# A change to a kernel

A Trainium2 kernel in raw Bass. Each change is traced through the code before it is run; then its result is given, and at the end why.

## The inputs

From the reference program:

~~~python
D_MODEL = 1024
BATCH = 1
SEQ = 1024
DEPTH = 2
N_MEM = 256
EPS = 1e-6
CHUNK = 64
CONV_W = 4
GLA_HEADS = 4
GLA_DK = 64
GLA_DV = 128
GLA_KEY = GLA_HEADS * GLA_DK
GLA_VAL = GLA_HEADS * GLA_DV
GLA_GATE_RANK = 16
GLA_GATE_NORM = 16.0
LRU_WIDTH = D_MODEL // 2
LRU_BLOCKS = 4
LRU_BLOCK = LRU_WIDTH // LRU_BLOCKS
LRU_C = 8.0
AB_IN = 2 * GLA_KEY + 2 * GLA_VAL + GLA_GATE_RANK + 2 * LRU_WIDTH
AB_MIX = GLA_VAL + LRU_WIDTH
GDN_HEADS = 8
GDN_DK = 128
GDN_DV = 128
GDN_KEY = GDN_HEADS * GDN_DK
GDN_VAL = GDN_HEADS * GDN_DV
GDN_CONV_CH = 2 * GDN_KEY + GDN_VAL
GDN_IN = GDN_CONV_CH + GDN_VAL + 2 * GDN_HEADS
XA_HEADS = 4
XA_DH = D_MODEL // XA_HEADS
D_FF = 4 * D_MODEL
N_EVEN = (DEPTH + 1) // 2
N_ODD = DEPTH // 2
kernel_name = "hybrid_gla_rglru_gdn_memxattn_block"
F32 = jnp.float32
~~~

The reference program's inputs, by name, type and shape:

~~~text
x: float32 [1, 1024, 1024]
mem: float32 [1, 256, 1024]
mix_pre_g: float32 [2, 1024]
mix_post_g: float32 [2, 1024]
ab_w_in: float32 [1, 1024, 2576]
gla_gk_w2: float32 [1, 16, 256]
gla_gk_b: float32 [1, 256]
gla_norm_g: float32 [1, 128]
lru_conv_w: float32 [1, 4, 512]
lru_conv_b: float32 [1, 512]
lru_w_a: float32 [1, 4, 128, 128]
lru_b_a: float32 [1, 512]
lru_w_x: float32 [1, 4, 128, 128]
lru_b_x: float32 [1, 512]
lru_lambda: float32 [1, 512]
ab_w_out: float32 [1, 1024, 1024]
gdn_w_in: float32 [1, 1024, 4112]
gdn_conv_w: float32 [1, 4, 3072]
gdn_a_log: float32 [1, 8]
gdn_dt_bias: float32 [1, 8]
gdn_norm_g: float32 [1, 128]
gdn_w_out: float32 [1, 1024, 1024]
xa_pre_g: float32 [2, 1024]
xa_mem_g: float32 [2, 1024]
xa_post_g: float32 [2, 1024]
xa_w_q: float32 [2, 1024, 1024]
xa_w_kv: float32 [2, 1024, 2048]
xa_w_o: float32 [2, 1024, 1024]
mlp_pre_g: float32 [2, 1024]
mlp_post_g: float32 [2, 1024]
mlp_w1: float32 [2, 1024, 4096]
mlp_w2: float32 [2, 4096, 1024]
~~~

## The kernel

This version passes the check below. Parts that the changes do not touch are left out, as marked.

~~~python
from contextlib import ExitStack
import concourse.bass as bass
from concourse import mybir
F32 = mybir.dt.float32
F32R = mybir.dt.float32r
U8 = mybir.dt.uint8
ALU = mybir.AluOpType
ACT = mybir.ActivationFunctionType
AX_X = mybir.AxisListType.X
ds = bass.ds
P = 128
D = 1024
SEQ = 1024
KT = D // P
HALF = 512
# ... lines 16 to 18 left out
LEVELS = 7
# ... lines 20 to 44 left out
class Steps:
    AHEAD = 2
    def __init__(self, sem, names):
        self.sem, self.names, self.next, self.left_out = sem, names.split(), 0, 0
    def credit(self, eng):
        self.eng = eng
        eng.sem_inc(self.sem, self.AHEAD * len(self.names))
    def at(self, name, i=0):
        return (i + self.AHEAD) * len(self.names) + (self.names.index(name) + 1)
    def done(self, ins, name, i=None):
        assert self.names[self.next] == name, (self.names[self.next], name)
        self.next = (self.next + 1) % len(self.names)
        ins.then_inc(self.sem, 1 + self.left_out)
        self.left_out = 0
        if i is not None:
            self.eng.wait_ge(self.sem, self.at(name, i))
    def leave_out(self, name):
        assert self.names[self.next] == name, (self.names[self.next], name)
        self.next = (self.next + 1) % len(self.names)
        self.left_out += 1
class Chain:
    def __init__(self, eng, sem):
        self.eng, self.sem, self.base, self.k = eng, sem, 0, 0
# ... lines 68 to 87 left out
        self.slot, self.prev, self.nth, self.after, self.lag = [], [], [], [], []
        self.at, self.by_hand, self.until = {}, set(), {}
# ... lines 90 to 129 left out
        plan.at[name] = (len(plan.slot), len(plan.banks))
# ... lines 131 to 144 left out
        plan.after[n] = plan.pair(6) if k == 2 else plan.unit(2)
# ... lines 146 to 211 left out
def build(nc, xT, memT, wstream, lru_w, gk_w2, pvec_in, consts_in, masks_in, outT):
# ... lines 213 to 215 left out
    with ExitStack() as ctx:
        def place(name, offset, shape, dt):
            return nc.alloc_sbuf_tensor_at(name, shape, dt, offset=base + offset)
        def sem(name):
            return ctx.enter_context(nc.semaphore(name))
# ... lines 221 to 233 left out
        sq = place("sq", 128800, [P, HALF], F32)
# ... lines 235 to 265 left out
        def tile(buf, t):
            return flat(buf[:, ds(t, 1), :])
        def part(t, hl):
            return act[:, ds(t, 1), hl, :].rearrange("p a n -> p (a n)")
        def bank(b, n=1):
            return flat(ps[:, b:b + n, :])
        def out_of(u):
            return bank(plan.banks[u][0], len(plan.banks[u]))
        E = [slice(e * HALF, (e + 1) * HALF) for e in range(2)]
        def uh(t, e):
            return unit(t)[:, E[e]]
        def hh(t, e):
            return hres[:, t, E[e]]
        def ph(t, hl, e):
            return act[:, t, hl, E[e]]
        def col(name, k=0):
            return pvec[:, ds(k + COL[name], 1)]
        def values_of(i):
            first, hl = (spare[:, :, E[0]], vsplit[:, :, E[0]]) if i < 4 else (vsplit[:, :, E[0]], vsplit[:, :, E[1]])
            return first, hl
        def over(ap, n):
            return ap.unsqueeze(2).to_broadcast([P, ap.shape[1], n])
        def every(ap, n):
            return ap.unsqueeze(1).to_broadcast([P, n, ap.shape[1]])
        SQ, SSQ, RSTD = 16, 18, 19
        w_in = [sem(f"w_in{s}") for s in range(4)]
        w_hi = sem("w_hi")
        w_split = sem("w_split")
        unit_done = sem("unit_done")
        evac = sem("evac")
        const_in, mask_in, x_in, m_in, lruw_in = (sem(f"{k}_in") for k in ("const", "mask", "x", "m", "lruw"))
        x_tile_in = [sem(f"x_tile{t}_in") for t in range(KT)]
        cols_in, cols_set = sem("cols_in"), sem("cols_set")
        act_chain, dve_chain = sem("act_chain"), sem("dve_chain")
        act_waits, dve_waits, pe_waits = sem("act_waits"), sem("dve_waits"), sem("pe_waits")
        first_sq, first_used = sem("first_sq"), sem("first_used")
        sq_done, sq_used = sem("sq_done"), sem("sq_used")
        stat_done, rstd_ready = sem("stat_done"), sem("rstd_ready")
        normed_done = sem("normed_done")
        hi_ready, act_ready = sem("hi_ready"), sem("act_ready")
        h_new = sem("h_new")
        mem_sq, mem_ssq, mem_stat, mem_rstd = sem("mem_sq"), sem("mem_ssq"), sem("mem_stat"), sem("mem_rstd")
        mem_n, mem_hi, mem_ready = sem("mem_n"), sem("mem_hi"), sem("mem_ready")
        vt_done, v_ready = sem("vt_done"), sem("v_ready")
        xa_s, xa_t, xa_v, xa_max, xa_exp, xa_norm, xa_pt, xa_o = (
            sem(f"xa_{k}") for k in ("scores", "transposed", "weighted", "max", "exp", "norm", "pt", "out"))
        xa_vhi, xa_vlo, xa_plo = sem("xa_v_hi"), sem("xa_v_lo"), sem("xa_pt_lo")
        hid_hi, hid_ready = sem("hid_hi"), sem("hid_ready")
        hid_val, t_raw, t_copy, t_hi = sem("hid_val"), sem("t_raw"), sem("t_copy"), sem("t_hi")
        w_sum, x_sum, x_hi, x_split = sem("w_sum"), sem("x_sum"), sem("x_hi"), sem("x_split")
        h_saved, h_back = sem("h_saved"), sem("h_back")
        gate_ready = sem("gate_ready")
        lru_conv, lru_lam, lru_in = sem("lru_conv"), sem("lru_lam"), sem("lru_in")
        lam_exp, lru_decay, lru_gain, lru_root, lru_y = (sem("lam_exp"), sem("lru_decay"), sem("lru_gain"),
                                                         sem("lru_root"), sem("lru_y"))
        gk_log, gk_part, gk_cum = sem("gk_log"), sem("gk_part"), sem("gk_cum")
        gla_zero = sem("gla_zero")
        gprep = Steps(sem("gla_prep"), "a b")
        gpool = Steps(sem("gla_pool"), "a b")
        gexp = Steps(sem("gla_exp"), "a b")
        gqd = Steps(sem("gla_query_decay"), "q")
        gsel = Steps(sem("gla_select"), "L0 L1 L2 L3 q")
        gstate = Steps(sem("gla_state"), "S")
        gev = Steps(sem("gla_evac"), "tr")
        gout = Steps(sem("gla_out"), "o")
        gpe = Steps(sem("gla_pe"), "L0 L1 L2 tr L3")
        gfin = Steps(sem("gla_fin_pe"), "o s")
        sig_ready, sig_done = sem("sig_ready"), sem("sig_done")
        o_sq, o_stat, o_rstd, o_n, o_gated = (sem(f"o_{k}") for k in ("sq", "stat", "rstd", "n", "gated"))
        lru_hi, lru_ready = sem("lru_hi"), sem("lru_ready")
        conv_done, silu_done = sem("conv_done"), sem("silu_done")
        z_used = sem("z_used")
        stored = [sem("stored0"), sem("stored1")]
        loaded = [[sem(f"loaded_{k}{g}") for k in "qkvz"] for g in range(2)]
        ba_t, ba_copy, ba_sig, ba_x, ba_exp, ba_g, ba_cum, ba_done = (
            sem("ba_t"), sem("ba_copy"), sem("ba_sig"), sem("ba_x"), sem("ba_exp"), sem("ba_g"), sem("ba_cum"),
            sem("ba_done"))
        inv = range(LEVELS - 1)
        gdn_first, z_sig, z_gated = sem("gdn_first"), sem("z_sig"), sem("z_gated")
        ppe = [Steps(sem(f"gdn_prep_pe{g}"), "kt qt grow g vt z qk " + " ".join(f"q{n} t{n} x{n}" for n in inv))
# ... lines 346 to 352 stand in the diff
        ppool = [Steps(sem(f"gdn_prep_pool{g}"), "LT qg kd") for g in range(2)]
        pdve = [Steps(sem(f"gdn_prep_dve{g}"), "m sc mn vb z at " + " ".join(f"z{n}" for n in inv)) for g in range(2)]
        fdve = [Steps(sem(f"gdn_fin_dve{g}"), "r st sv s ss") for g in range(2)]
        odve = [Steps(sem(f"gdn_out_dve{g}"), "o2 res lo") for g in range(2)]
        out_done = sem("out_done")
        HEADS = [(0, 0), (1, 0), (0, 1), (1, 1), (2, 0), (3, 0), (2, 1), (3, 1)]
        READY = {"mix0": 0, "out0": KT, "xq0": 2 * KT, "xo0": 4 * KT, "mlp0": 5 * KT, "mix1": 7 * KT, "xq1": 9 * KT,
                 "xo1": 11 * KT, "mlp1": 12 * KT}
        POST_A, POST_B, PRE_A, PRE_B = 2, 3, 4, 5
        def norm_no(b, which):
            return 4 * b + which
        def added(b, which):
            first = {POST_A: 7 if b in (2, 5) else 10, POST_B: 14, PRE_A: 21, PRE_B: 28}
            return 28 * b + first[which]
        def in_lin(first, *shape):
            n = 1
            for k in shape:
                n *= k
            names = "abc"[:len(shape)]
            return lin[:, first:first + n].rearrange(f"p ({' '.join(names)}) -> p {' '.join(names)}",
                                                     **dict(zip(names, shape)))
        HI0, HI_G = 2 * 2 * MLP_T + 6 * SEVEN_G, 6
        RDY0 = 2 * 2 * MLP_T + SEVEN_B * SEVEN_G
        def slot_loads(layer, n):
            n1 = plan.at[f"mlp{layer}.1"][0]
            return 16 * [plan.slot[m] for m in range(n1, n1 + 2 * MLP_T)].count(plan.slot[n])
        def quarter(buf, o, kh):
            v = buf[:].rearrange("p (o k j n) -> p o k j n", o=2, k=2, j=2)
            return v[:, o, :, kh, :]
        def pairs_of(ap):
            return ap.rearrange("p (k n) -> p k n", k=2)
        W2, W4 = 2 * CH, 4 * CH
        gla = {
            "E": [in_lin(j * 8 * W2, 8, 2, CH) for j in range(2)],
            "QE": [in_lin(18 * W2 + j * W2, 2, CH) for j in range(2)],
            "AT": [in_lin(20 * W2 + j * W4, 4, CH) for j in range(2)],
            "ktok": in_lin(20 * W2 + 2 * W4, 2, CH),
            "vtok": in_lin(21 * W2 + 2 * W4, 4, CH),
            "S": in_lin(21 * W2 + 3 * W4, 4, P),
            "sig": unit(18)[:, 0:HALF],
            "eq": bank(5)[:, W2:2 * W2].rearrange("p (h n) -> p h n", h=2),
            "decay": [small[:, 308 + 2 * j:310 + 2 * j].unsqueeze(2) for j in range(4)],
        }
        gs = [{name: small[:, 192 + 48 * g + 4 * k:196 + 48 * g + 4 * k] for k, name in
               enumerate(("rk", "sq", "g", "bt", "brk", "egt", "nb", "nbeg", "egs", "oss", "ro", "eq"))} for g in range(2)]
        def halves(ap, level):
            half = CH >> (level + 1)
            v = ap.rearrange("p h (n s t) -> p h n s t", s=2, t=half)
            return v[:, :, :, 0, :], v[:, :, :, 1, :]
        T64 = [(slice(64 * t, 64 * t + 64), slice(64 * t, 64 * t + 64)) for t in range(2)]
        Xc = unit(12)[:, 0:HALF].rearrange("p (m n) -> p m n", m=GDN_H // 2)
        Zc = unit(12)[:, HALF:SEQ].rearrange("p (h n) -> p h n", h=GDN_H)
        own = sq[:, 256:320]
        Qc = [sq[:, P * g:P * g + P].rearrange("p (t m n) -> p t m n", t=2, m=2) for g in range(2)]
        Qt = [sq[:, P * g:P * g + P].rearrange("p (m n) -> p m n", m=2) for g in range(2)]
        H = [range(4 * g, 4 * g + 4) for g in range(2)]
        def hd(t, g):
            return heads(t)[:, 4 * g:4 * g + 4, :]
        def un(t, g):
            return unit(t)[:, E[g]]
        def gb(g, k):
            return bank(4 * (1 - g) + k)
        def last_column(t, g):
            return hd(t, g)[:, :, CH - 1:CH].rearrange("p h o -> p (h o)")
        def upper(ap, lv):
            half = CH >> (lv + 1)
            return ap.rearrange("p h (n s t) -> p h n s t", s=2, t=half)[:, :, :, 1, :]
        def gdn_slots(link, slot, per, last_store=None):
            slot((0, 0), None, None, (1, 0))
            slot((1, 0), None, (0, 0), (0, 1))
            if last_store:
                last_store()
            def body(i):
                slot((0, i + 1), (0, i), (1, i), (1, i + 1))
                slot((1, i + 1), (1, i), (0, i + 1), (0, i + 2))
            link.loop(NCH - 2, per, body)
            slot((0, NCH - 1), (0, NCH - 2), (1, NCH - 2), (1, NCH - 1))
            slot((1, NCH - 1), (1, NCH - 2), (0, NCH - 1), None)
        block = ctx.enter_context(nc.Block())
        @block.sync
# ... lines 433 to 466 left out
        def _(pool):
# ... lines 468 to 498 left out
            def gdn(p, g):
                pool.wait_ge(pact[g].sem, pact[g].at("E", p))
# ... lines 501 to 503 left out
                pool.wait_ge(pact[g].sem, pact[g].at("kc", p))
# ... lines 505 to 535 left out
        def _(eng):
            A = nc.scalar.activation
            link = Chain(eng, act_chain)
            count = {"sq": 0, "split": 0}
# ... lines 540 to 560 left out
            def square(src, e, first):
                if first:
                    A(uh(SSQ, e), src, ACT.Square).then_inc(sq_done, 1)
                else:
                    eng.wait_ge(sq_used, count["sq"])
                    count["sq"] += 1
                    A(sq[:], src, ACT.Square).then_inc(sq_done, 1)
# ... lines 568 to 580 left out
            def pre_square(b, t, e):
# ... lines 582 to 584 left out
                else:
                    if t > 2:
                        eng.wait_ge(sq_used, count["sq"] - 1)
                    count["sq"] += 1
# ... lines 589 to 834 left out
            def mixer0():
# ... lines 836 to 894 left out
                    eng.wait_ge(gstate.sem, gstate.at("S", c - 1))
# ... lines 896 to 900 left out
                def output(c):
# ... lines 902 to 904 left out
                    A(sq[:], bank(6), ACT.Square).then_inc(o_sq, 1)
                def output_rms(c):
                    eng.wait_ge(o_stat, c + 1)
                    link(A(sq[:], bank(6), ACT.Ln, scale=1.0 / P, bias=eps_col))
                    A(bank(6), sq[:], ACT.Exp, scale=-0.5).then_inc(o_rstd, 1)
# ... lines 910 to 953 left out
            def mixer1():
# ... lines 955 to 959 left out
                def store(kind, h, s):
                    eng.dma_start(qkvz[kind, ds(h, 1), :, :].rearrange("h p n -> (h p) n"),
                                  unit(2 + s)).then_inc(stored[s], 16)
                def body(h, i=0):
                    u = u0 + 1 + 4 * (h - 1)
                    def silu(k, s, nth):
                        eng.wait_ge(conv_done, 3 * i + (3 * h + k + 1))
                        eng.wait_ge(stored[s], 32 * i + (32 * h + 16 * nth + 16))
                        A(unit(2 + s), unit(4 + k), ACT.Silu).then_inc(silu_done, 1)
                        eng.wait_ge(silu_done, 3 * i + (3 * h + k + 1 + 3))
                        store(k, i + h, s)
                    if h == GDN_H - 1:
                        silu(0, 0, 0)
                        silu(1, 1, 0)
                        return
                    if h:
                        splits(u + 1, 16 * i)
                    silu(0, 0, 0)
                    if h:
                        splits(u + 2, 16 * i)
                    silu(1, 1, 0)
                    if h:
                        splits(u + 3, 16 * i)
                    silu(2, 1, 1)
                    if h:
                        splits(u + 4, 16 * i)
                    eng.wait_ge(stored[0], 32 * i + (32 * h + 32))
                    eng.wait_ge(evac, 4 * i + (u + 4 if h else u0))
                    A(unit(2), unit(8), ACT.Silu).then_inc(z_used, 1)
                    eng.wait_ge(z_used, i + (h + 2))
                    store(3, i + h, 0)
                for u in range(u0 - 4, u0 + 2):
                    splits(u)
                body(0)
                eng.wait_ge(ba_copy, 1)
                beta = small[:, 64:128].rearrange("p (c h) -> p c h", c=NCH)
                ba = unit(9)[:, 0:128].rearrange("p (c k) -> p c k", c=NCH)
                A(beta, ba[:, :, 0:GDN_H], ACT.Sigmoid).then_inc(ba_sig, 1)
                eng.wait_ge(ba_x, 1)
                A(unit(9)[:, 192:256], unit(9)[:, 128:192], ACT.Abs).then_inc(ba_sig, 1)
                eng.wait_ge(ba_sig, 2)
                A(unit(9)[:, 192:256], unit(9)[:, 192:256], ACT.Exp, scale=-1.0)
                A(unit(9)[:, 256:264], pvec[:, COL["gdn_a_log"]:COL["gdn_a_log"] + 8], ACT.Exp).then_inc(ba_exp, 1)
                body(1)
                link.loop(GDN_H - 3, 0, lambda i: body(2, i))
                count["split"] += 4 * (GDN_H - 4)
                body(7)
                all_stored = 16 + 32 * GDN_H
                def load(kind, g, c):
                    eng.dma_start(hd(kind, g), qkvz[kind, 4 * g:4 * g + 4, :, ds(c * CH, CH)].rearrange("h p n -> p h n")) \
                        .then_inc(loaded[g][kind], 16)
                def loads(g, p):
                    eng.wait_ge(pdve[g].sem, pdve[g].at("at", p - 1))
                    eng.wait_ge(ppool[g].sem, ppool[g].at("qg", p - 1))
                    eng.wait_ge(fpe[g].sem, fpe[g].at("ks", p - 1))
                    for kind in (1, 0, 2):
                        load(kind, g, p)
                def key_squares(g, p):
                    eng.wait_ge(pdve[g].sem, pdve[g].at("sc", p - 1))
                    eng.wait_ge(ppe[g].sem, ppe[g].at("kt", p))
                    for k in range(4):
                        A(hd(14, g)[:, k, :], gb(g, 1)[:, k * P:(k + 1) * P], ACT.Square,
                          accum_out=gs[g]["rk"][:, k:k + 1])
                    eng.wait_ge(ppool[g].sem, ppool[g].at("kd", p - 1))
                    pact[g].done(A(un(7, g), gb(g, 1), ACT.Copy), "kc", p)
                def query_squares(g, p):
                    eng.wait_ge(fdve[g].sem, fdve[g].at("sv", p - 1))
                    eng.wait_ge(ppe[g].sem, ppe[g].at("qt", p))
                    for k in range(4):
                        last = A(hd(8, g)[:, k, :], gb(g, 2)[:, k * P:(k + 1) * P], ACT.Square,
                                 accum_out=gs[g]["sq"][:, k:k + 1])
                    pact[g].done(last, "sq")
                def norms(g, p):
                    link(A(gs[g]["rk"], gs[g]["rk"], ACT.Ln, bias=eps_col))
                    pact[g].done(A(gs[g]["rk"], gs[g]["rk"], ACT.Exp, scale=-0.5), "rk")
                def state_decay(g, p):
                    eng.wait_ge(fdve[g].sem, fdve[g].at("sv", p - 1))
                    eng.wait_ge(ppool[g].sem, ppool[g].at("qg", p - 1))
                    eng.wait_ge(pdve[g].sem, pdve[g].at("m", p))
                    pact[g].done(A(un(4, g), gb(g, 0), ACT.Exp), "eg")
# ... lines 1040 to 1045 stand in the diff
                    fact[g].done(A(un(16, g), gb(g, 3), ACT.Copy), "vn")
                def output_squares(g, c):
                    eng.wait_ge(fpe[g].sem, fpe[g].at("o", c))
                    for k in range(4):
                        last = A(hd(14, g)[:, k, :], gb(g, 3)[:, k * P:(k + 1) * P], ACT.Square,
                                 accum_out=gs[g]["oss"][:, k:k + 1])
                    fact[g].done(last, "osq")
                def output_rms(g, c):
                    eng.wait_ge(fdve[g].sem, fdve[g].at("ss", c))
                    link(A(gs[g]["ro"], gs[g]["oss"], ACT.Ln))
                    oact[g].done(A(gs[g]["ro"], gs[g]["ro"], ACT.Exp, scale=-0.5), "ro")
                def result_hi(g, c):
                    eng.wait_ge(odve[g].sem, odve[g].at("res", c))
                    met()
                    oact[g].done(A(act[:, 4 * g:4 * g + 4, 0, ds(c * CH, CH)], hd(19, g), ACT.Copy), "hi")
                def level(g, p, n):
                    eng.wait_ge(ppe[g].sem, ppe[g].at(f"q{n}", p))
                    if n == LEVELS - 2:
                        copy = A(Qt[g], gb(g, 0)[:, 0:P].rearrange("p (m n) -> p m n", m=2), ACT.Copy)
                    else:
                        copy = A(Qc[g], ps[:, 4 * (1 - g):4 * (1 - g) + 2, 0:64].rearrange("p t (m n) -> p t m n", m=2), ACT.Copy)
                    pact[g].done(copy, f"q{n}")
                    eng.wait_ge(ppe[g].sem, ppe[g].at(f"t{n}", p))
                    pact[g].done(A(Xc[:, 2 * g:2 * g + 2, :], gb(g, 2)[:, 0:2 * P].rearrange("p (m n) -> p m n", m=2),
                                   ACT.Copy), f"t{n}")
                def diagonal(g, p):
                    for r, at in T64:
                        copy = A(heads(13)[r, 4 * g:4 * g + 4, at], Zc[r, 4 * g:4 * g + 4, :], ACT.Copy)
                    pact[g].done(copy, "zd")
                def last_values():
                    eng.wait_ge(conv_done, 3 * GDN_H)
                    eng.wait_ge(stored[1], all_stored - 16)
                    A(unit(3), unit(11), ACT.Silu).then_inc(silu_done, 1)
                    eng.wait_ge(silu_done, 3 * GDN_H + 3)
                    store(2, GDN_H - 1, 1)
                def last_gate(k):
                    e, raw, sig = k % 2, uh(19, k % 2), uh(3, k % 2)
                    if k < 2:
                        eng.wait_ge(evac, u0 + 29)
                        link(A(sig, raw, ACT.Exp, scale=-1.0))
                    elif k < 4:
                        link(A(sig, sig, ACT.Ln, bias=one_col))
                    else:
                        A(sig, sig, ACT.Exp, scale=-1.0).then_inc(z_sig, 1)
                def last_gate_store():
                    eng.wait_ge(z_gated, 1)
                    eng.dma_start(qkvz[3, GDN_H - 1, :, :], unit(19)).then_inc(stored[0], 16)
                def first_slot():
                    load(1, 0, 0)
                    load(0, 0, 0)
                    eng.wait_ge(stored[0], all_stored - 16)
                    load(2, 0, 0)
                    for k in range(2):
                        split_hi(plan.at["out1"][0] + k)
                    key_squares(0, 0)
                    last_values()
# ... lines 1102 to 1111 stand in the diff
                def slot(inverse, old, fin, prep):
                    second, third = not fin, fin and not old
                    if inverse:
                        level(*inverse, 0)
                    if second:
                        last_gate(0)
                    if old:
                        output_rms(*old)
                    if fin and not third:
# ... lines 1121 to 1126 stand in the diff
                        level(*inverse, 1)
                    if prep:
                        state_decay(*prep)
                    if fin:
                        new_values(*fin)
                    if prep:
                        decay(*prep)
                    if second:
                        last_gate(2)
                    if inverse:
                        level(*inverse, 2)
                    if second:
                        last_gate(3)
                    if third:
# ... lines 1141 to 1148 stand in the diff
                    if inverse:
                        level(*inverse, 3)
                    if second:
                        last_gate(4)
                    if inverse:
                        level(*inverse, 4)
                    if second:
                        last_gate(5)
                    if old:
                        result_hi(*old)
                    if fin:
                        output_squares(*fin)
                    if inverse:
                        level(*inverse, 5)
                        diagonal(*inverse)
                    if third:
                        split_hi(plan.at["out1"][0] + 2)
                first_slot()
                gdn_slots(link, slot, 4, lambda: eng.wait_ge(stored[0], all_stored))
                load(3, 1, NCH - 1)
                output_rms(0, NCH - 1)
                new_values(1, NCH - 1)
                result_hi(0, NCH - 1)
                output_squares(1, NCH - 1)
                output_rms(1, NCH - 1)
                split_hi(plan.at["out1"][0] + 3)
                result_hi(1, NCH - 1)
            for s in (gexp, gqd, gev, gout, *pact, *fact, *oact):
                s.credit(eng)
            for t in range(KT):
                eng.dma_start(hres[:, t, :], xT[:, t, :]).then_inc(x_tile_in[t], 16)
            eng.dma_start(unit(10), lru_w).then_inc(lruw_in, 16)
            eng.dma_start(small[0:16, 0:256], gk_w2).then_inc(lruw_in, 16)
            eng.dma_start(unit(14, 2), masks_in.rearrange("p m n -> p (m n)")).then_inc(mask_in, 16)
            nc.scalar.preload_act_table_set("natural_log_exp_and_others")
            eng.wait_ge(cols_in, 16)
            eng.wait_ge(cols_set, 2)
            split_hi(0)
            first_part(0)
            split_hi(1)
            for t in range(1, KT):
                first_part(t)
            split_hi(2)
            link(A(small[:, 284:288], pvec[:, COL["lru_lambda"]:COL["lru_lambda"] + 4], ACT.Abs))
            A(small[:, 284:288], small[:, 284:288], ACT.Exp, scale=-1.0).then_inc(lam_exp, 1)
            first_rstd()
            mixer0()
            for layer in range(2):
                if layer:
                    mixer1()
                mixer_out(layer)
                attention(layer)
                mlp(layer)
        @block.vector
        def _(eng):
            V = nc.vector
            TT, TS, STT = V.tensor_tensor, V.tensor_scalar, V.scalar_tensor_tensor
            link = Chain(eng, dve_chain)
            count = {"sq": 0, "adds": 0, "normed": 0, "split": 0}
            def met():
                eng.sem_inc(dve_waits, 1)
            def split_lo(n, before=0):
                assert n == count["split"], n
                count["split"] += 1
                s = plan.slot[n]
                eng.wait_ge(w_hi, before + (n + 1))
                TT(wlo[s][:], wraw[s][:], whi[s][:].bitcast(F32), ALU.subtract).then_inc(w_split, 1)
            def splits(u, before=0):
                for n in plan.splits(u):
                    if n >= count["split"]:
                        split_lo(n, before)
            def add_square(e, first, src=None):
                count["sq"] += 1
                if first:
                    return
                eng.wait_ge(sq_done, count["sq"])
                eng.wait_ge(sq_used, count["adds"])
                count["adds"] += 1
                TT(uh(SSQ, e), uh(SSQ, e), sq[:] if src is None else src, ALU.add).then_inc(sq_used, 1)
            def pre_square(t, e):
# ... lines 1229 to 1866 left out
            def mixer1():
# ... lines 1868 to 1880 left out
                pre_sums(2, 1)
                normalised(norm_no(2, PRE_B))
                for k in range(4, 8):
                    fresh(k)
                def scaled(u, out, i=0):
                    splits(u, 4 * i)
                    eng.wait_ge(unit_done, 4 * i + (u + 1))
                    TT(out, out_of(u), unit(RSTD), ALU.mult).then_inc(evac, 1)
                def body(h, i=0):
                    u = u0 + 1 + 4 * (h - 1)
                    for k in range(4):
                        last = h == GDN_H - 1 and k >= 2
                        if k == 3:
                            if h and not last:
                                eng.wait_ge(z_used, i + (h + 1))
                                scaled(u + 3, unit(8), i)
                            continue
                        src = unit(10 if last else k % 2)
                        if last:
                            split_lo(plan.at["out1"][0])
                        if h:
                            scaled(u + k, src, i)
                            eng.wait_ge(evac, 4 * i + (u + k + 1))
                        elif k == 2:
                            src = unit(10)
                        eng.wait_ge(silu_done, 3 * i + (3 * h + k + 1))
                        convolve(src, unit(11 if last else 4 + k), lambda tap: col("gdn_conv_w", 4 * i + (4 * h + 32 * k + tap)),
                                 None, conv_done)
                        eng.wait_ge(conv_done, 3 * i + (3 * h + k + 1))
                scaled(u0, unit(7))
                eng.wait_ge(evac, u0)
                body(0)
                grids = unit(9)
                def grid(first, n=8):
                    return grids[:, first:first + NCH * n].rearrange("p (c k) -> p c k", c=NCH)
                eng.wait_ge(ba_t, 1)
                V.tensor_copy(grid(0, 16), heads_of(bank(4, 2))[:, :, 0:16]).then_inc(ba_copy, 1)
                eng.wait_ge(ba_copy, 1)
                dt = pvec[:, COL["gdn_dt_bias"]:COL["gdn_dt_bias"] + 8]
                TT(grid(128), grid(0, 16)[:, :, 8:16], every(dt, NCH), ALU.add).then_inc(ba_x, 1)
                body(1)
                eng.wait_ge(ba_exp, 1)
                log1p(grids[:, 192:256], grids[:, 320:384], grids[:, 384:448], grids[:, 448:512])
                link(TS(grids[:, 128:192], grids[:, 128:192], 0.0, None, ALU.max))
                link(TT(grids[:, 320:384], grids[:, 320:384], grids[:, 128:192], ALU.add))
                link(TT(grid(320), grid(320), every(grids[:, 256:264], NCH), ALU.mult))
                TS(grids[:, 512:576], grids[:, 320:384], -1.0, None, ALU.mult).then_inc(ba_g, 1)
                link.loop(GDN_H - 3, 9, lambda i: body(2, i))
                count["split"] += 4 * (GDN_H - 4)
                eng.wait_ge(ba_cum, 1)
                link(V.tensor_copy(small[:, 0:64], bank(6)[:, 0:64]))
                link(V.memset(unit(15), 0.0))
                link(V.memset(unit(13), 0.0))
                for r, at in T64:
                    copy = V.tensor_copy(own[r], ident[r, at])
                link(copy)
                eng.wait_ge(ba_sig, 2)
                def on_pe(steps, name, i):
                    eng.wait_ge(steps.sem, steps.at(name, i))
                on_act = on_pool = on_pe
                def scalars(g, p):
                    return V.tensor_copy(small[:, 200 + 48 * g:208 + 48 * g].rearrange("p (f h) -> p f h", f=2),
                                         small[:, 0:128].rearrange("p (f n) -> p f n", f=2)[:, :, ds(p * GDN_H + 4 * g, 4)])
                for g in range(2):
                    scalars(g, 0).then_inc(gdn_first, 1)
                body(7)
                def differences(g, p):
                    on_pool(ppool[g], "kd", p - 1)
                    on_pe(ppe[g], "grow", p)
                    link(TT(hd(6, g), over(gs[g]["g"], CH), heads_of(gb(g, 0)), ALU.subtract))
                    pdve[g].done(STT(out=un(6, g), in0=un(6, g), scalar=-1.0, in1=un(6, g), op0=ALU.mult, op1=ALU.min), "m")
                def identity(g, p):
                    on_act(pact[g], "zd", p - 1)
                    link(V.tensor_copy(Zc[:, 4 * g:4 * g + 4, :], every(own, 4)))
                def factors(g, p):
                    on_act(pact[g], "gt", p)
                    link(TT(gs[g]["brk"], gs[g]["bt"], gs[g]["rk"], ALU.mult))
                    link(STT(out=gs[g]["nb"], in0=gs[g]["brk"], scalar=-1.0, in1=gs[g]["rk"], op0=ALU.mult, op1=ALU.mult))
                    pdve[g].done(TT(gs[g]["nbeg"], gs[g]["nb"], gs[g]["egt"], ALU.mult), "sc")
                def values_(g, p):
# ... lines 1961 to 1966 stand in the diff
                                   scalar=gs[g]["nb"][:, k:k + 1], in1=hd(6, g)[:, k, :], op0=ALU.mult, op1=ALU.mult)
                    pdve[g].done(last, "mn")
                def seed(g, p):
                    on_pe(ppe[g], "z", p)
                    met()
                    at = (LEVELS - 2) % 2 * 64
                    pairs = masks[:, COMPACT + (LEVELS - 2) // 2, at:at + 64]
                    pdve[g].done(V.copy_predicated(Zc[:, 4 * g:4 * g + 4, :], every(pairs, 4),
                                                   gb(g, 1)[:, 0:256].rearrange("p (h n) -> p h n", h=4)), "z")
                def scores(g, p):
                    on_pool(ppool[g], "LT", p)
                    on_pe(ppe[g], "qk", p)
                    pdve[g].done(TT(un(11, g), gb(g, 2), un(5, g), ALU.mult), "at")
                def level(g, p, n):
                    lv = LEVELS - 2 - n
                    w = 32 if lv else 64
                    on_pe(ppe[g], f"x{n}", p)
                    met()
                    for o in range(2):
                        hs = slice(4 * g + o, 4 * g + 4, 2)
                        data = gb(g, o)[:, 0:2 * w]
                        if lv:
                            new = upper(Zc[:, hs, :], lv)
                            at = (lv - 1) % 2 * 64
                            mask = upper(masks[:, COMPACT + (lv - 1) // 2, at:at + 64].unsqueeze(1), lv) \
                                .to_broadcast(list(new.shape))
                            copy = V.copy_predicated(new, mask, data.rearrange("p (m n t) -> p m n t", m=2,
                                                                               t=new.shape[3]))
                        else:
                            copy = V.tensor_copy(heads(13)[0:64, hs, 64:P], data[0:64].rearrange("p (m n) -> p m n", m=2))
                    pdve[g].done(copy, f"z{n}")
                def rhs(g, c):
                    on_pe(fpe[g], "ks", c)
                    for k in range(4):
                        last = STT(out=hd(9, g)[:, k, :], in0=gb(g, 3)[:, k * P:(k + 1) * P],
                                   scalar=gs[g]["nbeg"][:, k:k + 1], in1=hd(9, g)[:, k, :], op0=ALU.mult, op1=ALU.add)
                    fdve[g].done(last, "r")
                def next_scalars(g, c):
                    fdve[g].done(scalars(g, c if isinstance(c, int) and c == NCH - 1 else c + 1), "st")
                def kept_scalars(g, c):
                    TS(gs[g]["eq"], gs[g]["sq"], EPS * P, EPS * EPS * P, ALU.mult, ALU.add)
                    fdve[g].done(V.tensor_copy(gs[g]["egs"], last_column(4, g)), "sv")
                def state(g, c):
                    on_pe(fpe[g], "o", c)
                    for k in range(4):
                        s = hd(15, g)[:, k, :]
                        last = STT(out=s, in0=s, scalar=gs[g]["egs"][:, k:k + 1], in1=gb(g, 0)[:, k * P:(k + 1) * P],
                                   op0=ALU.mult, op1=ALU.add)
                    fdve[g].done(last, "s")
                def output_squares(g, c):
                    on_act(fact[g], "osq", c)
                    fdve[g].done(STT(out=gs[g]["oss"], in0=gs[g]["oss"], scalar=1.0 / P, in1=gs[g]["eq"], op0=ALU.mult,
                                     op1=ALU.add), "ss")
                def output_scaled(g, c):
                    on_act(oact[g], "ro", c)
                    odve[g].done(TT(hd(19, g), heads_of(gb(g, 3)), over(gs[g]["ro"], P), ALU.mult), "o2")
                def result(g, c):
                    on_pe(ope[g], "ot", c)
                    eng.wait_ge(loaded[g][3], 16 * c + 16)
                    odve[g].done(STT(out=un(19, g), in0=gb(g, 3), scalar=col("gdn_norm_g"), in1=un(3, g), op0=ALU.mult,
                                     op1=ALU.mult), "res")
                def result_lo(g, c):
                    on_act(oact[g], "hi", c)
                    odve[g].done(TT(act[:, 4 * g:4 * g + 4, 1, ds(c * CH, CH)], hd(19, g),
                                    act[:, 4 * g:4 * g + 4, 0, ds(c * CH, CH)].bitcast(F32), ALU.subtract), "lo")
                def first_slot():
                    differences(0, 0)
                    split_lo(plan.at["out1"][0] + 1)
                    identity(0, 0)
                    factors(0, 0)
                    matrix(0, 0)
                    scaled(u0 + 28, unit(19))
                    values_(0, 0)
                    seed(0, 0)
                    eng.wait_ge(silu_done, 3 * GDN_H + 3)
                    scores(0, 0)
                def last_gate():
                    eng.wait_ge(z_sig, 2)
                    TT(unit(19), unit(19), unit(3), ALU.mult).then_inc(z_gated, 1)
                def slot(inverse, old, fin, prep):
# ... lines 2047 to 2073 left out
                    if fin and not prep:
                        fdve[fin[0]].leave_out("s")
# ... lines 2076 to 2095 left out
                fdve[1].leave_out("s")
# ... lines 2097 to 2101 left out
            for s in (gsel, gstate, *pdve, *fdve, *odve):
# ... lines 2103 to 2124 left out
        def _(eng):
# ... lines 2126 to 2219 left out
            def output_stat(c):
                eng.wait_ge(o_sq, c + 1)
                mm(bank(6), ones, sq[:], start=True, stop=True).then_inc(o_stat, 1)
# ... lines 2223 to 2424 left out
                    eng.wait_ge(gstate.sem, gstate.at("S", c - 1))
# ... lines 2426 to 2430 left out
                    eng.wait_ge(gstate.sem, gstate.at("S", c - 1))
# ... lines 2432 to 2484 left out
            def mixer1():
# ... lines 2486 to 2525 left out
                def decays(g, p):
                    if isinstance(p, int) and p == 0:
                        eng.wait_ge(gdn_first, g + 1)
                    else:
                        on(fdve[g], "st", p - 1)
# ... lines 2531 to 2535 left out
                def raw_keys(g, p):
                    on(pdve[g], f"z{LEVELS - 2}", p - 1)
                    if isinstance(p, int) and p == 0:
                        if g:
                            eng.wait_ge(evac, u0 + 29)
                        else:
                            eng.wait_ge(gdn_first, 2)
# ... lines 2543 to 2547 left out
                def raw_values(g, p):
                    eng.wait_ge(loaded[g][2], 16 * p + 16)
                    on(pact[g], "sq", p)
                    ppe[g].done(turned(gb(g, 2), heads(2), g), "vt")
                def gram(g, p):
                    on(pact[g], "kc", p)
# ... lines 2554 to 2565 left out
                def state_keys(g, c):
                    on(fdve[g], "s", c - 1)
                    on(odve[g], "o2", c - 1)
                    fpe[g].done(each(gb(g, 3), K, S, g), "ks")
                def new_values(g, c):
                    on(fdve[g], "r", c)
                    on(pact[g], "zd", c)
# ... lines 2573 to 2575 left out
                def state_update(g, c):
                    on(fact[g], "vn", c)
                    on(ppool[g], "kd", c)
                    on(pact[g], "eg", c + 1)
                    fpe[g].done(each(gb(g, 0), KD, VN, g), "su")
                def output(g, c, first):
                    on(fdve[g], "s", c - 1)
                    if isinstance(c, int) and c == NCH - 1:
# ... lines 2584 to 2591 left out
                def output_transposes(g, c):
                    on(odve[g], "o2", c)
                    if not (isinstance(c, int) and c == NCH - 1):
                        on(fdve[g], "r", c + 1)
# ... lines 2596 to 2621 left out
                def level(g, p, n, between):
                    on(pdve[g], f"z{n - 1}" if n else "z", p)
                    if n == 0:
                        on(fdve[g], "s", p - 1)
# ... lines 2626 to 2634 left out
                    on(pact[g], f"t{n}", p)
# ... lines 2636 to 2651 left out
                def slot(inverse, old, fin, prep):
# ... lines 2653 to 2683 left out
                    for n, between in zip(inv, (raw, valued, squared, turned_outputs, rest, scored)):
# ... lines 2685 to 2809 left out
~~~

## The check

Each version is built for the chip and then run in the instruction-level simulator with its race detector on. The run must end, and the outputs must be finite and agree with the reference within bounds. A version can fail by a data race, a semaphore race, a deadlock, NaN or inf, wrong values, a read of memory that it has not written, or a refusal by the build. The simulator fills memory that was never written with NaN and refuses most reads of bytes that still belong to an earlier tile.

## Change 1, to the kernel above

~~~diff
--- before.py
+++ after.py
@@ -346,7 +346,7 @@
                for g in range(2)]
         fpe = [Steps(sem(f"gdn_fin_pe{g}"), "ks vn su o") for g in range(2)]
         ope = [Steps(sem(f"gdn_out_pe{g}"), "ot") for g in range(2)]
-        pact = [Steps(sem(f"gdn_prep_act{g}"), "kc eg E rk gt sq " + " ".join(f"q{n} t{n}" for n in inv) + " zd")
+        pact = [Steps(sem(f"gdn_prep_act{g}"), "kc rk gt eg E sq " + " ".join(f"q{n} t{n}" for n in inv) + " zd")
                 for g in range(2)]
         fact = [Steps(sem(f"gdn_fin_act{g}"), "vn osq") for g in range(2)]
         oact = [Steps(sem(f"gdn_out_act{g}"), "ro hi") for g in range(2)]
@@ -1040,6 +1040,10 @@
                 def decay(g, p):
                     pact[g].done(A(un(6, g), un(6, g), ACT.Exp), "E")
                 def token_decay(g, p):
+                    if isinstance(p, int) and p == 0:
+                        eng.wait_ge(gdn_first, g + 1)
+                    else:
+                        eng.wait_ge(fdve[g].sem, fdve[g].at("st", p - 1))
                     pact[g].done(A(gs[g]["egt"], gs[g]["g"], ACT.Exp), "gt")
                 def new_values(g, c):
                     eng.wait_ge(fpe[g].sem, fpe[g].at("vn", c))
@@ -1102,10 +1106,10 @@
                     nc.scalar.preload_act_table_set("natural_log_exp_and_others")
                     load(1, 1, 0)
                     load(0, 1, 0)
+                    norms(0, 0)
+                    token_decay(0, 0)
                     state_decay(0, 0)
                     decay(0, 0)
-                    norms(0, 0)
-                    token_decay(0, 0)
                     query_squares(0, 0)
                     eng.wait_ge(stored[1], all_stored)
                     load(2, 1, 0)
@@ -1121,6 +1125,8 @@
                         load(3, *fin)
                     if prep:
                         key_squares(*prep)
+                        norms(*prep)
+                        token_decay(*prep)
                     if second:
                         last_gate(1)
                     if inverse:
@@ -1141,8 +1147,6 @@
                         last_gate_store()
                         load(3, *fin)
                     if prep:
-                        norms(*prep)
-                        token_decay(*prep)
                         query_squares(*prep)
                     if inverse and not (isinstance(inverse[1], int) and inverse[1] == NCH - 1):
                         loads(inverse[0], inverse[1] + 1)
@@ -1961,6 +1965,7 @@
                     on_pe(ppe[g], "vt", p)
                     pdve[g].done(TT(hd(9, g), heads_of(gb(g, 2)), over(gs[g]["brk"], P), ALU.mult), "vb")
                 def matrix(g, p):
+                    on_act(pact[g], "E", p)
                     on_pe(ppe[g], "g", p)
                     for k in range(4):
                         last = STT(out=hd(10, g)[:, k, :], in0=gb(g, 1)[:, k * P:(k + 1) * P],
~~~

### Trace

1. The hunks in order.
   - `pact` names go from "kc eg E rk gt sq …" to "kc rk gt eg E sq …". The semaphore and the name count are unchanged.
   - `token_decay` gains a wait on `gdn_first` (p = 0) or `fdve` "st" p-1. It reads `g` and writes `egt` in `small`.
   - ACT `first_slot`: `norms` and `token_decay` move ahead of `state_decay`.
   - ACT `slot`: the same pair moves from after `level(*inverse, 2)` to directly behind `key_squares`, ahead of level 1.
   - The old place in `slot` loses the pair.
   - DVE `matrix` gains `on_act(pact[g], "E", p)`.

2. Does the issue order match the new list, as the assert in `done` demands? For prep the order is `key_squares` (kc), `norms` (rk), `token_decay` (gt), `state_decay` (eg), `decay` (E), `query_squares` (sq). The q/t/zd names follow in the next slot, when that group is `inverse`. In slot((0,i+1),(0,i),(1,i),(1,i+1)) inverse is group 0 and prep group 1, so the interleaved levels advance the other `Steps`. `first_slot` has the same order. The assert holds.

3. With 6+12+1 = 19 names, `at` for rk moves from position 4 to 2, gt 5 to 3, eg 2 to 4 and E 3 to 5. All increments come from ACT, a strict FIFO queue per the Trainium skill's tensor-engine page, and every wait looks its number up by name. Increment and wait stay paired.

4. Which waiter used gt as proof of eg or E? `factors` waits gt and reads `rk`, `egt` and `bt`; rk still precedes gt. `matrix` reads `hd(6, g)`, written in place by `decay`, and now waits E itself. `kept_scalars` reads `last_column(4, g)`, the eg result. It runs for c after `matrix` of c in the earlier prep slot, whose E wait also covers eg. Pool waits E and kc by name; PE waits kc, sq, eg, zd and t. No printed reader is left uncovered.

5. RAW on `g`: formerly m stood in front through `state_decay`. `scalars` writes columns 200+48g to 208+48g, which are `g` and `bt`. At p = 0, group 0 waits `gdn_first` 1 and group 1 waits 2, matching the two increments in order. At p = 1, "st" of c = 0 copies row c+1 = 1, the right row. A middle trip p = i+1 waits "st" i, which copied row i+1. The last prep, (1, NCH-1), waits "st" NCH-2, which copied row NCH-1. Values are right.

6. WAR: could `scalars` for p+1 overwrite `g` before `token_decay(p)` reads it? "st" p follows "r" p, and DVE's `factors(p)` earlier waited gt p. Could `egt` be overwritten before `factors(p-1)` reads it? `key_squares` waits "sc" p-1, whose last instruction reads `egt`. `rk` has the same guard. Both close.

7. RAW inside ACT: `norms` now immediately follows `key_squares`, whose accumulator outputs fill `rk`. `done(..., "kc", p)` waits on the kc copy's completion, issued after the four squares on the FIFO queue. The Ln to Exp pair goes through `link`. Each slot still has one link in `output_rms` and one in `norms`, so 4 per two-slot body stands.

8. Deadlock: ACT now needs "st" p-1 before level 1 of the other group rather than after it. Previously `state_decay`, right after level 1, needed m p, hence grow p; PE's `decays` waits "st" p-1 too. Thus "st" was already required before level 2. The new demand fails only if DVE issues `next_scalars` behind its level 1, whose z1 needs ACT's q1 and t1. "st" needs `rhs`, which waits only ks; ks needs "s" c-1 and "o2" c-1, earlier work. Level 0 on ACT still precedes the new wait. The DVE slot order is left out, so this is not proved, but nothing printed makes a cycle.

9. The new `matrix` wait: formerly gt came after level 2 on ACT, and `factors` already blocked for it. E comes after level 1 and `new_values`, before level 2, so this asks for an earlier point than before. In `first_slot`, E needs m from `differences`, ahead of `matrix` on DVE. No cycle arises.

10. No bank, shape or operand is new: the moved ops read and write `small` in SBUF. The riskiest new access is the early read of `g`, closed by `fdve[g].at("st", p - 1)`; the residual risk is the unseen place of `next_scalars`. The forecast is a pass.

Verdict before the run: it passes the check (chance of passing: 84 in 100).

### Result

The version passed the check. It also gave the right result on a Trainium2 chip.

## Why change 1 passed

A near version failed with a data race:

~~~text
RaceCondition: Single-core race (core 0)
READ(work_69) without proper synchronization with prior op WRITE(work_69) which is Activation instruction #934, but this READ is only synchronized with Activation instructions through #932.
Prior Instruction I-2455 : ACT Activation out=[dt.float32@work_69_set+6144:[[20480, 128], [1, 512]]] in=[dt.float32@work_69_set+6144:[[20480, 128], [1, 512]], 0, 1, 0] func=ActivationFunctionType.Exp  update:S[gdn_prep_act0]++1
[cut]
~~~

From that version to this one:

~~~diff
--- before.py
+++ after.py
@@ -1966,4 +1966,5 @@
                     pdve[g].done(TT(hd(9, g), heads_of(gb(g, 2)), over(gs[g]["brk"], P), ALU.mult), "vb")
                 def matrix(g, p):
+                    on_act(pact[g], "E", p)
                     on_pe(ppe[g], "g", p)
                     for k in range(4):
~~~

The risk is `matrix`, which reads `hd(6, g)` after ACT's `decay` rewrites it in place: `A(un(6, g), un(6, g), ACT.Exp)`. In the kernel before the change the names ran "kc eg E rk gt", so the wait on gt in `factors`, issued earlier on the same DVE queue, also proved eg and E. In the new order "kc rk gt eg E", gt proves neither. The added `on_act(pact[g], "E", p)` restores the order directly.

The near version differs only by that line. Its message names an ACT Exp whose input and output are the same `work_69` range at 6144, 512 wide, which updates `gdn_prep_act0`. That fits `decay` of group 0, since 6144 = 6 × 1024. The read is synchronized through #932, while the write is #934. In `first_slot` of the new order, where no level stands between them, that gap of two fits gt, eg, E, counting back from E. The message does not print the reader; it is likely the `STT` in `matrix`.

The rule comes from the code and the message: of ACT's compute work, a wait on one step covers only what was issued up to it.

The trace in hindsight. The forecast was right. Step 4 decided it: `factors` waits gt, and `matrix` "now waits E itself". The near run confirms that this wait is needed.

Step 8 is too narrow in "fails only if DVE issues `next_scalars` behind its level 1". PE's `level` also waits `on(pact[g], f"t{n}", p)`, so `state_keys` of p-1 placed behind the other group's level 1 on PE, in the slot that preps p, would hang as well. Both places are left out, so the step rested on unseen order; the pass settles that doubt for this version.

Step 10 called "the early read of `g`" the riskiest access. That read is closed by its "st" wait; the access that a near version showed to fail is the read of `hd(6, g)`. The other counts hold: 19 names, positions 2, 3, 4 and 5, and 4 links per body.

To carry over. When steps that share one counting semaphore are reordered on their engine, list every reader that relied on a later step's count to cover an earlier one, and check that it now waits for a step at or after its producer.
